# A change to a kernel

A Trainium2 kernel in raw Bass. Each change is traced through the code before it is run; then its result is given, and at the end why.

## The inputs

From the reference program:

~~~python
D_MODEL = 1024
BATCH = 1
SEQ = 512
DEPTH = 2
GRID_W = 64
CTX_LEN = 256
N_MIXERS = 2
N_CONV_LAYERS = (DEPTH + 1) // 2
N_ATTN_LAYERS = DEPTH // 2
CONV_WIDTH = 31
HEAD_DIM = 64
N_HEADS = D_MODEL // HEAD_DIM
N_KV_HEADS = N_HEADS // 4
GQA_GROUP = N_HEADS // N_KV_HEADS
QKV_DIM = (N_HEADS + 2 * N_KV_HEADS) * HEAD_DIM
WINDOW = 128
BLOCK = 128
ROPE_BASE = 10000.0
D_FF = 2816
FFN_CONV_WIDTH = 3
EPS = 1e-6
NEG = -1e30
DEPTH_2 = 1
MIX_WIDTH = D_MODEL
ATTN_HEADS = 6
ATTN_KV_HEADS = 2
ATTN_GROUP = ATTN_HEADS // ATTN_KV_HEADS
ATTN_WIDTH = ATTN_HEADS * HEAD_DIM
ATTN_KV_WIDTH = ATTN_KV_HEADS * HEAD_DIM
BLOCK_Q = 128
N_BUCKETS = 32
MAX_EXACT = N_BUCKETS // 2
MAX_DISTANCE = WINDOW
RWKV_HEADS = 6
RWKV_HEAD_DIM = 64
RWKV_WIDTH = RWKV_HEADS * RWKV_HEAD_DIM
D_DECAY_LORA = 32
D_AAA_LORA = 32
D_MV_LORA = 16
D_GATE_LORA = 64
RWKV_SHIFT_COLS = 3 * RWKV_WIDTH + D_DECAY_LORA + D_AAA_LORA + D_GATE_LORA
MEM_TOKENS = 256
MEM_HEADS = 4
CONV_WIDTH_2 = 3
def setup_inputs(seed=0):
    out = dict(first_inputs(seed))
    for name, value in second_inputs(seed + 1).items():
        if name != "x":
            out[name + "_2"] = value
    return out
def setup_inputs(seed=0):
    import zlib
    import numpy as np
    out = dict(_drawn_inputs(seed))
    spreads = {}
    factors = {'norm1_g': 3.09,
     'conv_b_pw1': 8.0,
     'conv_b_dw': 4.605,
     'conv_ln_g': 2.749,
     'conv_ln_b': 7.936,
     'conv_b_pw2': 4.519,
     'attn_sink': 64.0,
     'ffn_b_dw': 4.151,
     'attn_q_norm_2': 5.678,
     'attn_k_norm_2': 5.225,
     'attn_sinks_2': 41.488,
     'rwkv_w2_2': 8.394,
     'rwkv_k_k_2': 26.946,
     'rwkv_ln_b_2': 33.91,
     'mem_norm_g_2': 6.989,
     'mem_q_norm_2': 8.0,
     'mem_k_norm_2': 8.0,
     'conv_b_2': 11.91,
     'rel_bias_2': 4.381,
     'rwkv_a2_2': 3.026,
     'rwkv_k_a_2': 4.545,
     'rwkv_ln_w_2': 6.387,
     'ffn_norm_g_2': 2.743}
    for name, (base, spread) in spreads.items():
        noise = np.random.default_rng([zlib.crc32(name.encode()), seed]).standard_normal(out[name].shape)
        drawn = base * np.exp(spread * noise) if base else spread * noise
        out[name] = jnp.asarray(drawn.astype(out[name].dtype))
    for name, factor in factors.items():
        out[name] = (out[name] * factor).astype(out[name].dtype)
    return out
~~~

## The kernel

This version passes the check below. Parts that the changes do not touch are left out, as marked.

~~~python
from contextlib import ExitStack
import concourse.bass as bass
from concourse import mybir
import numpy as np
P = 128
D = 1024
KD = D // P
SEQ = 512
CTX = 256
TOK = SEQ + CTX
DFF = 2816
FT = DFF // P
# ... lines 13 to 32 left out
def done(n):
    return n + LEAD
# ... lines 35 to 58 left out
Q0, ROWS_OF, _q = {}, {}, 0
ROWS_AT = []
for _name, _chunks, _rows in STREAMS:
    Q0[_name], ROWS_OF[_name] = _q, _rows
# ... lines 63 to 71 left out
def constants():
# ... lines 73 to 93 left out
    before = np.where(k >= q, 0.0, NEG).astype(np.float32)
    after = np.where(k <= q, 0.0, NEG).astype(np.float32)
    first = np.concatenate([rot, low, high, cos, sin, before, after], 1)
# ... lines 97 to 143 left out
        self.raw = at("raw", r_raw, [2, HALF * P])
        self.w_hi = at("w_hi", r_whi, [2, HALF * P], F32R)
        r_wlo = region(2 * w)
        self.w_lo = at("w_lo", r_wlo, [2, HALF * P], F32R)
# ... lines 148 to 290 left out
    def sem(self, name, counting=True):
        return self.ctx.enter_context(self.nc.semaphore(name))
# ... lines 293 to 312 left out
def build_in(nc, ctx, A, out, stop):
    M = Program(nc, ctx, A)
    sem = M.sem
# ... lines 316 to 320 left out
    s_ada = [sem(f"s_ada{i}", False) for i in range(ADA_FIRST)]
    s_mod = [sem(f"s_mod{i}", False) for i in range(4)]
    s_modt = sem("s_modt", False)
    s_ring = [sem(f"s_ring{i}", False) for i in range(4)]
    s_kf = sem("s_kf", False)
    s_mem = sem("s_mem", False)
# ... lines 327 to 332 stand in the diff
    start_t = sem("start_t")
    start_c = sem("start_c")
    zero_ready = sem("zero_ready")
    sc_ready = sem("sc_ready")
    mod_rows = sem("mod_rows")
    mod_t = sem("mod_t")
    mod_ready = sem("mod_ready")
    sq_ready = sem("sq_ready")
    sq_used = sem("sq_used")
    stat_ready = sem("stat_ready")
    rms_ready = sem("rms_ready")
    rstd_ready = sem("rstd_ready")
    t_ready = sem("t_ready")
    y_ready = sem("y_ready")
    x_ready = sem("x_ready")
    h_ready = sem("h_ready")
    half_tile = sem("half_tile")
    half_h = sem("half_h")
    half_stat = sem("half_stat")
    half_sd = sem("half_sd")
    half_rt = sem("half_rt")
    half_back = sem("half_back")
    half_t = sem("half_t")
    half_y = sem("half_y")
    half_x = sem("half_x")
# ... lines 358 to 361 left out
    v_ready = sem("v_ready")
    tap_done = sem("tap_done")
# ... lines 364 to 366 left out
    cv_cent = sem("cv_cent")
# ... lines 368 to 370 left out
    ln_rt = sem("ln_rt")
# ... lines 372 to 402 left out
    order = ["start", "ada", "n10", "pw1", "ln", "pw2", "n20", "ffn0", "n11", "qkv", "attn", "wo",
             "n21", "ffn1", "final", "mix", "w_in", "mixers", "w_out", "ffn2_norm", "ffn2"]
    if stop:
        order = order[:order.index(stop) + 1]
    streams_of = {"pw1": ["pw1"], "pw2": ["pw2"], "qkv": ["qkv"], "wo": ["wo"],
# ... lines 408 to 414 left out
    w_src = {"pw1": rows(A["conv_w_pw1"][0], 8), "pw2": rows(A["conv_w_pw2"][0], 8),
             "qkv": rows(A["attn_w_qkv"][0], 8), "wo": rows(A["attn_w_o"][0], 8),
# ... lines 417 to 432 left out
    def load_stream(sp, name):
        K, q0 = ROWS_OF[name], Q0[name]
        n, full = N_CHUNKS[name], N_CHUNKS[name] // 4
        def one(it, u):
            slot = (q0 + u) % 2
            c = column(name, it, u)
            if not isinstance(c, int):
                c = sp.snap(c)
            sp.wait_ge(lo_ready, done(q0 + 4 * it + u - 1))
            sp.dma_start(M.raw[:, slot, 0:K * P].rearrange("p (k c) -> p k c", c=P),
                         w_src[name][:, :, bass.ds(c, P)]).then_inc(s_raw[slot], 16)
        if full >= 2 and name not in ("qkv", "w_in"):
# ... lines 445 to 449 left out
        for i in range(4 * full, n):
            if name == "qkv" and i == 2:
                sp.wait_ge(tile_done, done(Q0["qkv"]))
# ... lines 453 to 456 left out
    def low_stream(pool, name, first=0, last=None):
        K, q0 = ROWS_OF[name], Q0[name]
        n, full = N_CHUNKS[name], N_CHUNKS[name] // 4
        def one(it, u):
            slot = (q0 + u) % 2
            pool.wait_ge(hi_ready, done(q0 + 4 * it + u + 1))
            pool.tensor_tensor(M.w_lo[:, slot, 0:K * P], M.raw[:, slot, 0:K * P],
                               M.w_hi[:, slot, 0:K * P].bitcast(F32), ALU.subtract).then_inc(lo_ready, 1)
        if last is not None:
            for i in range(first, last):
                one(i // 4, i % 4)
            return
        if full >= 2:
            with pool.Fori(0, full) as it:
                for u in range(4):
                    one(it, u)
        else:
            full = 0
# ... lines 475 to 484 stand in the diff
            pool.tensor_tensor(M.w_lo[:, slot, 0:K * P], M.raw[:, slot, 0:K * P],
                               M.w_hi[:, slot, 0:K * P].bitcast(F32), ALU.subtract).then_inc(lo_ready, 1)
    def high(act, name, it, u):
        q0 = Q0[name]
        if isinstance(it, int):
            q = q0 + 4 * it + u + 2
            if q >= q_end:
                return
            K = ROWS_AT[q]
        else:
            K = ROWS_OF[name]
        slot = (q0 + u) % 2
        act.wait_ge(s_raw[slot], raw_count(q0, it, u + 2))
        act.wait_ge(tile_done, done(q0 + 4 * it + u + 1))
        act.activation(M.w_hi[:, slot, 0:K * P], M.raw[:, slot, 0:K * P], ACT.Copy).then_inc(hi_ready, 1)
    def high_first(act):
        for q in range(min(2, q_end)):
            act.wait_ge(s_raw[q], 16)
            act.activation(M.w_hi[:, q, 0:ROWS_AT[q] * P], M.raw[:, q, 0:ROWS_AT[q] * P], ACT.Copy)\
                .then_inc(hi_ready, 1)
# ... lines 505 to 510 left out
    def tile_products(pe, name, u, t0, tn, k, at=None, ends=None):
        K, q0 = ROWS_OF[name], Q0[name]
        slot, pair = (q0 + u) % 2, PW1_PAIR[u] if name == "pw1" else (q0 + u) % 4
        hi, lo = moved(name)
        wh = M.w_hi[:, slot, k * P:(k + 1) * P]
        wl = M.w_lo[:, slot, k * P:(k + 1) * P]
        at = t0 if at is None else at
        o = M.pair(pair, at, at + tn)
        first, last = ends or (k == 0, k == K - 1)
        pe.matmul(o, wh, hi[:, k, t0:t0 + tn], start=first, stop=False)
        pe.matmul(o, wh, lo[:, k, t0:t0 + tn], start=False, stop=False)
        return pe.matmul(o, wl, hi[:, k, t0:t0 + tn], start=False, stop=last)
    def chunk_start(pe, name, it, u):
        q0 = Q0[name]
        pe.wait_ge(lo_ready, done(q0 + 4 * it + u + 1))
        if name == "pw1" and u % 2 == 0:
            pe.wait_ge(gate_ready, done(2 * it + u // 2))
        else:
            pe.wait_ge(evac, done(q0 + 4 * it + u - 3))
    def products(pe, name, it, u, segs, from_g=0):
        chunk_start(pe, name, it, u)
        for n, (t0, tn) in enumerate(segs):
            for k in range(ROWS_OF[name]):
                if from_g and n == 0 and u == 0 and isinstance(it, int) and it == 0:
                    pe.wait_ge(g_ready, done(from_g - HALF + k + 1))
                mm = tile_products(pe, name, u, t0, tn, k)
        mm.then_inc(tile_done, 1)
    LAG = 3
    def first_two(pe, name, segs, norm, between=None):
        for step in range(KD + LAG):
            for u, k in ((0, step), (1, step - LAG)):
                if not 0 <= k < KD:
                    continue
                if k == 0:
                    chunk_start(pe, name, 0, u)
                if u == 0 and isinstance(norm, Deferred):
                    pe.wait_ge(norm.x, done(k + 1))
                elif u == 0:
                    pe.wait_ge(x_ready, done(8 * NN[norm] + k + 1))
                for t0, tn in segs:
                    mm = tile_products(pe, name, u, t0, tn, k)
                if k == KD - 1:
# ... lines 553 to 579 stand in the diff
        for m, part in ((6, 0), (7, 0), (6, 1), (7, 1)):
            t0, t1 = PARTS[norm][part]
            if part == 0:
                chunk_start(pe, name, 1, m - 4)
            for k in range(ROWS_OF[name]):
                if (m, part) == (7, 1) and k == at[0]:
# ... lines 586 to 588 left out
                mm = tile_products(pe, name, m - 4, t0, t1 - t0, k, part_cols(norm, part)[0])
            mm.then_inc(tile_done if part else half_tile, 1)
# ... lines 591 to 602 left out
    def first_two_down(pe, name, segs, from_g):
        for u, ks in ((0, range(0, HALF - 1)), (1, range(0, 5)), (0, (HALF - 1,)), (1, range(5, HALF))):
            if ks[0] == 0:
                chunk_start(pe, name, 0, u)
            for k in ks:
                if u == 0:
                    pe.wait_ge(g_ready, done(from_g - HALF + k + 1))
                for t0, tn in segs:
                    mm = tile_products(pe, name, u, t0, tn, k)
            if ks[-1] == HALF - 1:
                mm.then_inc(tile_done, 1)
    def stream_pe(pe, name, segs_of, from_g=0, norm=None, between=None):
        woven = norm or name in ("down00", "down01")
        if norm in SPLIT:
            first_two_halves(pe, name, norm, 2)
        elif norm:
            first_two(pe, name, segs_of(0, 0), norm, between)
        elif woven:
            first_two_down(pe, name, segs_of(0, 0), from_g)
        for it, u in peeled_chunks(pe, N_CHUNKS[name]) if woven else chunks(pe, N_CHUNKS[name]):
            if woven and isinstance(it, int) and it == 0 and u < 2:
                continue
            if name in EARLY and isinstance(it, int) and 4 * it + u >= 6:
                continue
# ... lines 627 to 629 left out
    def start_sp(sp):
        sp.dma_start(M.kb[:, :], A["k_base"]).then_inc(s_kb, 16)
        sp.wait_ge(zero_ready, done(1))
        for name, r in PARAM_ROWS:
            src = A[name]
            if name.endswith("norm_2") and r == 1:
# ... lines 636 to 639 left out
                continue
# ... lines 641 to 668 left out
    def pw1_sp(sp):
        def w(i):
# ... lines 671 to 673 left out
            if i >= 2:
                sp.wait_ge(lo_ready, done(q0 + i - 1))
            c = column("pw1", i // 4, i % 4)
            sp.dma_start(M.raw[:, (q0 + i) % 2, 0:KD * P].rearrange("p (k c) -> p k c", c=P),
# ... lines 678 to 688 left out
        sp.wait_ge(x_ready, done(8))
# ... lines 690 to 787 left out
    def mods_back_act(act):
        for i in range(4):
            act.wait_ge(s_mod[i], 64 * written(MOD_GROUPS + i))
        act.wait_ge(v_ready, done(7))
# ... lines 792 to 794 left out
    def taps_pe(pe, j):
        pe.wait_ge(v_ready, done(j + 1))
# ... lines 797 to 803 left out
    def pw1_pe(pe):
# ... lines 805 to 810 left out
        first, second, third = pairs_of(0)
# ... lines 812 to 836 left out
    def ada_dve(dve):
# ... lines 838 to 841 left out
        dve.drain().then_inc(mod_ready, 1)
    def ada_rest_dve(dve):
# ... lines 844 to 853 left out
        dve.drain().then_inc(mod_ready, 1)
# ... lines 855 to 867 left out
    def norm_source(eng, name, k):
        if name == "ln":
            eng.wait_ge(cv_cent, done(k + 1))
# ... lines 871 to 878 left out
    def norm_pe(pe, name):
        i, pair, w = NN[name], norm_pair(name), NORM_W[name]
        pe.wait_ge(evac, done(NORM_Q[name]))
        pe.wait_ge(sq_used, done(7 * i + 7))
        for t0, tn in (BOTH if w == TOK else LAT):
# ... lines 884 to 886 left out
    SPLIT = ["n20", "n11", "n21"]
# ... lines 888 to 894 left out
        t0, t1 = PARTS[norm][part]
# ... lines 896 to 899 left out
        part = PIECES[n][1]
        return (0, NORM_W[name]) if part is None else PARTS[name][part]
    def wait_h(eng, name, k, part):
        if part == 0 and k >= 6:
            eng.wait_ge(half_h, done(2 * SPLIT.index(name) + k - 5))
        else:
            eng.wait_ge(h_ready, done(H[NORM_H[name]] - 8 + k + 1))
    def square_act(act, name, n):
        before = sums_before(name)
        t0, t1 = piece_cols(name, n)
# ... lines 910 to 915 left out
        if n == 0:
            act.wait_ge(x_ready, done(8 * NN[name]))
# ... lines 918 to 921 left out
        if n >= 3:
            act.wait_ge(sq_used, done(before + n - 2))
        dst = M.n_sq[:, n % 2, t0:t1] if n else M.n_t[:, 0, t0:t1]
        act.activation(dst, src, ACT.Square).then_inc(sq_ready, 1)
    def add_square_dve(dve, name, n):
        if n == 0:
            return
        t0, t1 = piece_cols(name, n)
        dve.wait_ge(sq_ready, done(squares_before(name) + n + 1))
        if n > 1:
            dve.wait_ge(sq_used, done(sums_before(name) + n - 1))
        dve.tensor_tensor(M.n_t[:, 0, t0:t1], M.n_sq[:, n % 2, t0:t1], M.n_t[:, 0, t0:t1], ALU.add).then_inc(sq_used, 1)
    def half_sums(pe, norm, part):
        t0, t1 = PARTS[norm][part]
        nb, q = (t1 - t0) // P, NORM_Q[norm]
        pe.wait_ge(sq_used, done(sums_before(norm) + (7, 9)[part]))
        pe.wait_ge(evac, done(q - 3 + part))
# ... lines 939 to 944 left out
        t0, t1 = PARTS[norm][part]
        return M.gate[0:(t1 - t0) // P, which, SEQ + part * P:SEQ + (part + 1) * P]
    def half_root_act(act, norm, part):
        t0, t1 = PARTS[norm][part]
        nb, q = (t1 - t0) // P, NORM_Q[norm]
        act.wait_ge(half_stat, done(2 * SPLIT.index(norm) + part + 1))
        act.activation(half_row(norm, part, 1), M.pair((q + part) % 4, SEQ, SEQ + P)[0:nb, :], ACT.Sqrt, scale=1.0 / D,
                       bias=M.one[0:nb, 0:1]).then_inc(half_sd, 1)
    def half_root_dve(dve, norm, part):
        dve.wait_ge(half_sd, done(2 * SPLIT.index(norm) + part + 1))
        dve.reciprocal(half_row(norm, part, 0), half_row(norm, part, 1)).then_inc(half_rt, 1)
    def half_roots(pe, norm, part):
        t0, t1 = PARTS[norm][part]
        nb = (t1 - t0) // P
        at = part_cols(norm, part)[0]
        pe.wait_ge(half_rt, done(2 * SPLIT.index(norm) + part + 1))
        if part == 0:
            pe.wait_ge(half_h, done(2 * SPLIT.index(norm) + 1))
        else:
            pe.wait_ge(evac, done(NORM_Q[norm] - 1))
# ... lines 965 to 969 left out
        t0, t1 = PARTS[norm][0]
# ... lines 971 to 973 left out
    def half_times_dve(dve, norm, k):
        t0, t1 = PARTS[norm][0]
        ni = SPLIT.index(norm)
        a, b = part_cols(norm, 0)
        if k == 0:
            dve.wait_ge(half_back, done(2 * ni + 1))
        wait_h(dve, norm, k, 0)
        if k >= 2:
            dve.wait_ge(half_x, done(8 * ni + k - 1))
        dve.scalar_tensor_tensor(out=half_ps(norm, k), in0=M.h[:, k, t0:t1], scalar=half_scale(norm, 0, k)[0],
                                 in1=M.pair(norm_pair(norm), a, b), op0=ALU.mult, op1=ALU.mult).then_inc(half_t, 1)
    def half_low_dve(dve, norm, k):
        t0, t1 = PARTS[norm][0]
        ni = SPLIT.index(norm)
        dve.wait_ge(half_y, done(8 * ni + k + 1))
        dve.scalar_tensor_tensor(out=M.x_lo[:, k, t0:t1], in0=half_ps(norm, k), scalar=half_scale(norm, 0, k)[1],
                                 in1=M.x_hi[:, k, t0:t1].bitcast(F32), op0=ALU.add, op1=ALU.subtract).then_inc(half_x, 1)
    def half_high_act(act, norm, k):
        t0, t1 = PARTS[norm][0]
        act.wait_ge(half_t, done(8 * SPLIT.index(norm) + k + 1))
# ... lines 994 to 996 left out
        t0, t1 = PARTS[norm][1]
        return M.n_t[:, 1, t0:t1]
    def rest_tile(norm, k):
        t0, t1 = PARTS[norm][1]
        return M.n_y[:, k % 2, 0:t1 - t0]
    def rest_root_act(act, norm):
        act.wait_ge(half_back, done(2 * SPLIT.index(norm) + 2))
        a, b = part_cols(norm, 1)
        act.activation(rest_root(norm), M.pair(norm_pair(norm), a, b), ACT.Copy).then_inc(rest_r, 1)
    def rest_high_act(act, norm, k):
        t0, t1 = PARTS[norm][1]
        act.wait_ge(rest_t, done(8 * SPLIT.index(norm) + k + 1))
        if k >= 2:
            act.wait_ge(x_ready, done(8 * NN[norm] + k - 1))
        scale, shift = half_scale(norm, 1, k)
        act.activation(M.n_y[:, k % 2, t0:t1], rest_tile(norm, k), ACT.Identity, scale=scale, bias=shift)
        act.drain()
        act.activation(M.x_hi[:, k, t0:t1], M.n_y[:, k % 2, t0:t1], ACT.Copy).then_inc(rest_y, 1)
    def rest_pool(pool, norm):
        t0, t1 = PARTS[norm][1]
        ni = SPLIT.index(norm)
        def low(k):
            pool.wait_ge(rest_y, done(8 * ni + k + 1))
            pool.tensor_tensor(M.x_lo[:, k, t0:t1], M.n_y[:, k % 2, t0:t1], M.x_hi[:, k, t0:t1].bitcast(F32),
                               ALU.subtract).then_inc(x_ready, 1)
        pool.wait_ge(rest_r, done(ni + 1))
        for k in range(KD):
            wait_h(pool, norm, k, 1)
# ... lines 1025 to 1030 stand in the diff
        own(6)
        square_act(act, norm, 5)
        own(7)
        square_act(act, norm, 6)
        square_act(act, norm, 7)
        own(8)
# ... lines 1037 to 1042 left out
        half_high_act(act, norm, 1)
        half_root_act(act, norm, 1)
        high(act, stream, 1, 3)
        half_high_act(act, norm, 2)
        rest_root_act(act, norm)
        half_high_act(act, norm, 3)
# ... lines 1049 to 1055 stand in the diff
        own(6)
        add_square_dve(dve, norm, 5)
        own(7)
        add_square_dve(dve, norm, 6)
        add_square_dve(dve, norm, 7)
        own(8)
        half_root_dve(dve, norm, 0)
        add_square_dve(dve, norm, 8)
        for k in range(KD):
            half_times_dve(dve, norm, k)
            if k == 0:
                own(9)
                add_square_dve(dve, norm, 9)
                continue
# ... lines 1070 to 1108 left out
    def parts_act(act, X, k):
        t0, t1 = X.cols
        if X is MEMO:
            act.wait_ge(mem_ready, done(k + 1))
        else:
            act.wait_ge(h_ready, done(H["down11" if X is MIX else "w_out"] - 8 + k + 1))
        if k == 0 and X is FFN2:
            V_S.after(act, "lo3")
        elif k == 0:
            act.wait_ge(tile_done, done(Q0["down11"]))
# ... lines 1119 to 1126 left out
    def parts_dve(dve, X, k):
        t0, t1 = X.cols
        dve.wait_ge(X.high, done(k + 1))
        dve.scalar_tensor_tensor(out=X.lo[:, k, :], in0=M.h[:, k, t0:t1], scalar=X.gain(k),
                                 in1=X.hi[:, k, :].bitcast(F32), op0=ALU.mult, op1=ALU.subtract).then_inc(X.x, 1)
# ... lines 1132 to 1145 left out
    def memo_stats_pe(pe):
        pe.wait_ge(MEMO.sum, done(7))
        pe.wait_ge(evac, done(Q0["mem_kv"] - 1))
        pe.matmul(memo_ps(), ones, M.n_t[:, 0, SEQ:TOK], start=True, stop=True).then_inc(mix_stat, 1)
    def mix_stats_pe(pe):
        pe.wait_ge(MIX.sum, done(7))
        pe.wait_ge(mix_sd, done(1))
        pe.wait_ge(evac, done(Q0["w_in"]))
# ... lines 1154 to 1184 left out
    def norm_act(act, name):
# ... lines 1186 to 1197 left out
        if name == "n10":
# ... lines 1199 to 1201 left out
            act.wait_ge(mod_ready, done(1))
        for k in range(KD):
            act.wait_ge(t_ready, done(8 * i + k + 1))
            if k >= 2:
                act.wait_ge(x_ready, done(8 * i + k - 1))
            elif name != "ln":
                act.wait_ge(rstd_ready, done(i + (i < 2)))
# ... lines 1209 to 1215 left out
    def norm_dve(dve, name):
# ... lines 1217 to 1219 left out
        else:
# ... lines 1221 to 1224 left out
            dve.reciprocal(M.pair(pair, 0, w), M.n_y[:, 0, 0:w]).then_inc(rstd_ready, 1)
            dve.wait_ge(rstd_ready, done(i + (i < 2)))
        if name == "n10":
            ada_dve(dve)
        def low(k):
            dve.wait_ge(y_ready, done(8 * i + k + 1))
            dve.tensor_tensor(M.x_lo[:, k, 0:w], M.n_y[:, k % 2, 0:w], M.x_hi[:, k, 0:w].bitcast(F32),
                              ALU.subtract).then_inc(x_ready, 1)
        for k in range(KD):
            src = norm_source(dve, name, k)
            dve.tensor_tensor(M.n_t[:, k % 2, 0:w], M.pair(pair, 0, w), src, ALU.mult).then_inc(t_ready, 1)
# ... lines 1236 to 1238 left out
    def prime(eng, sems):
        for s_ in sems:
            eng.drain().then_inc(s_, LEAD)
# ... lines 1242 to 1257 left out
    def finish_pe(pe):
        pe.wait_ge(h_ready, done(H[h_count[order[-1]]]))
        pe.wait_ge(evac, done(q_end))
        pe.wait_ge(x_ready, done(8 * sum(st in NN for st in order)))
# ... lines 1262 to 1274 left out
    M.rows_out_t = rows_out
# ... lines 1276 to 1280 left out
    DVE_TAPS = TAPS - PE_TAPS - POOL_TAPS
    NEXT_AT = 12
    def pw1_dve(dve):
        q0 = Q0["pw1"]
        cw = COL["conv_w_dw"]
        def gated(j):
            dve.wait_ge(tile_done, done(q0 + 2 * j + 2))
# ... lines 1288 to 1292 left out
            ins.then_inc(v_ready, 1)
        dve.wait_ge(zero_ready, done(3))
        gated(0)
        for j in range(8):
            dve.wait_ge(v_ready, done(j + 1))
            dve.wait_ge(pe_taps, done(j + 1))
            for i in range(DVE_TAPS):
# ... lines 1300 to 1302 left out
                for n, (t0, t1, at) in enumerate(((0, SEQ, VLAT), (SEQ, TOK, VCTX))):
# ... lines 1304 to 1306 left out
                    step = (2 * DVE_TAPS + 1) * j + 2 * i + n
                    if i:
                        dve.wait_ge(tap_done, done(step - 1))
                    dve.scalar_tensor_tensor(out=o, in0=src, scalar=w, in1=o, op0=ALU.mult, op1=ALU.add)\
                        .then_inc(tap_done, 1)
            dve.wait_ge(tap_done, done((2 * DVE_TAPS + 1) * (j + 1) - 1))
            dve.wait_ge(pool_tap, done(SUMS * (j + 1)))
            dve.tensor_tensor(M.pair(j % 2), M.pc[:, j % 2, :], M.pair(j % 2), ALU.add).then_inc(tap_done, 1)
    SUMS = POOL_TAPS - 1
    def tap_act(act, j, n):
        m = SUMS * j + n - 1
        if n == 0:
            act.wait_ge(v_ready, done(j + 1))
            if j >= 2:
                act.wait_ge(tap_done, done((2 * DVE_TAPS + 1) * (j - 1)))
# ... lines 1322 to 1326 left out
        for t0, t1, at in ((0, SEQ, VLAT), (SEQ, TOK, VCTX)):
# ... lines 1328 to 1337 left out
    def pw1_act(act):
        groups = 0
        def sigmoid(j):
            act.wait_ge(tile_done, done(Q0["pw1"] + 2 * j + 1))
            if j >= 2:
                act.wait_ge(v_ready, done(j - 1))
# ... lines 1344 to 1376 left out
    def copy_conv(act, j):
        pair = j % 2
        act.wait_ge(tap_done, done((2 * DVE_TAPS + 1) * (j + 1)))
        act.activation(M.cv[:, j, :], M.pair(pair), ACT.Identity, bias=M.col("conv_b_dw", j)).then_inc(cv_ready, 1)
        act.wait_ge(cv_ready, done(j + 1))
        act.drain().then_inc(evac, 2)
    def mean_pe(pe):
        pair = Q0["pw2"] % 4
        pe.wait_ge(evac, done(Q0["pw2"] - 4))
# ... lines 1386 to 1395 left out
    def ln_pe(pe):
        i = NN["ln"]
        pe.wait_ge(evac, done(NORM_Q["ln"]))
        for k in range(KD):
# ... lines 1400 to 1403 left out
            mm.then_inc(sq_used if k < KD - 1 else stat_ready, 1)
        pe.wait_ge(ln_rt, done(1))
# ... lines 1406 to 1409 left out
    def ln_square_act(act, k):
        i = NN["ln"]
        if k == 0:
            act.wait_ge(x_ready, done(8 * i))
        act.wait_ge(cv_cent, done(k + 1))
        if k >= 2:
            act.wait_ge(sq_used, done(7 * i + k - 1))
# ... lines 1417 to 1420 left out
    def ln_root_dve(dve):
        dve.wait_ge(ln_sd, done(1))
        dve.reciprocal(ln_row(0), ln_row(1)).then_inc(ln_rt, 1)
# ... lines 1424 to 1449 left out
    def mean_dve(dve):
        pair = Q0["pw2"] % 4
        dve.wait_ge(mu_ready, done(1))
        for k in range(KD):
            dve.scalar_tensor_tensor(out=M.cv[:, k, :], in0=M.pair(pair), scalar=-1.0 / D, in1=M.cv[:, k, :],
                                     op0=ALU.mult, op1=ALU.add).then_inc(cv_cent, 1)
    def pw2_act(act):
        q0 = Q0["pw2"]
# ... lines 1458 to 1463 left out
        def piece(n):
            m, part = PIECES[n]
            if part:
                act.wait_ge(tile_done, done(q0 + m + 1))
# ... lines 1468 to 1470 left out
        for m in range(6):
            high(act, "pw2", m // 4, m % 4)
            act.wait_ge(tile_done, done(q0 + m + 1))
# ... lines 1474 to 1477 left out
    def pw2_dve(dve):
        q0 = Q0["pw2"]
        def piece(n):
# ... lines 1481 to 1484 left out
            if part:
                ins.then_inc(evac, 1)
            dve.drain().then_inc(h_ready if part else half_h, 1)
        for m in range(6):
            dve.wait_ge(f_res, done(m + 1))
            dve.tensor_tensor(M.h[:, m, :], M.pair((q0 + m) % 4), M.h[:, m, :], ALU.add).then_inc(evac, 1)
            dve.drain().then_inc(h_ready, 1)
# ... lines 1492 to 1501 left out
    def up_act(act, b, hf, w):
        name = f"up{b}{hf}"
        q0, g0 = Q0[name], HALF * (2 * b + hf)
        zero_tap = SHIFTS[b].index(0)
        for i in range(2 * HALF):
            it, u = i // 4, i % 4
            if u % 2 == 0:
                high(act, name, it, u)
                continue
            j, slot = 2 * it + u // 2, u // 2
# ... lines 1512 to 1515 left out
            else:
                act.wait_ge(tile_done, done(q0 + 4 * it + u + 1))
            for t, pr, dst in ((0, pa, M.f_a), (1, pb, M.f_b)):
                ins = act.activation(dst[:, slot, 0:w], M.pair(pr, 0, w), ACT.Identity,
# ... lines 1520 to 1522 left out
            act.wait_ge(taps_ready, done(g + 1))
            act.activation(M.pair(pa, 0, w), M.f_a[:, slot, 0:w], ACT.Silu).then_inc(silu_ready, 1)
            act.wait_ge(prod_ready, done(g + 1))
            g_hi = M.g2_hi if b == 2 else M.g_hi
            act.activation(g_hi[:, bass.ds(j, 1), 0:w], M.pair(pb, 0, w), ACT.Copy).then_inc(ghi_ready, 1)
    def up_dve(dve, b, hf, w):
# ... lines 1529 to 1534 stand in the diff
                o = M.pair((q0 + u) % 4, 0, w)
                dve.wait_ge(tile_done, done(q0 + 4 * it + u + 1))
                ins = dve.tensor_tensor(o, o, M.rt[:, :], ALU.mult)
                if u % 2:
                    ins.then_inc(scaled, 1)
            if u % 2 == 0:
                continue
            j, slot = 2 * it + u // 2, u // 2
# ... lines 1543 to 1545 left out
            for n, tap in enumerate(t for t in range(3) if SHIFTS[b][t]):
# ... lines 1547 to 1549 left out
                for t, pr, dst in ((0, pa, M.f_a), (1, pb, M.f_b)):
                    for t0, t1 in segs:
                        o0, o1 = (t0 - sh, t1) if sh < 0 else (t0, t1 - sh)
                        ins = dve.scalar_tensor_tensor(
                            out=dst[:, slot, o0:o1], in0=M.pair(pr, o0 + sh, o1 + sh),
                            scalar=ffn_cols(b, tap, t, hf, j), in1=dst[:, slot, o0:o1],
# ... lines 1556 to 1558 left out
            dve.tensor_tensor(M.pair(pb, 0, w), M.pair(pa, 0, w), M.f_b[:, slot, 0:w], ALU.mult)\
                .then_inc(prod_ready, 1)
            dve.wait_ge(ghi_ready, done(g + 1))
            dve.tensor_tensor(g_lo[:, bass.ds(j, 1), 0:w], M.pair(pb, 0, w),
                              g_hi[:, bass.ds(j, 1), 0:w].bitcast(F32), ALU.subtract).then_inc(g_ready, 1)
            dve.drain().then_inc(evac, 2)
    def plain_high(act, name):
        for it, u in chunks(act, N_CHUNKS[name]):
# ... lines 1567 to 1571 left out
            if isinstance(it, int):
                early_act(act, name, 4 * it + u)
        early_act(act, name, 8)
    def piece_dve(dve, name, n, gain):
        m, part = PIECES[n]
        norm, q0 = EARLY[name], Q0[name]
        t0, t1 = PARTS[norm][part]
        a, b = part_cols(norm, part)
        if part:
            dve.wait_ge(tile_done, done(q0 + m + 1))
        else:
            dve.wait_ge(half_tile, done(2 * SPLIT.index(norm) + m - 5))
        o = M.h[:, m, t0:t1]
        dve.scalar_tensor_tensor(out=o, in0=M.pair((q0 + m) % 4, a, b), scalar=gain, in1=o, op0=ALU.mult, op1=ALU.add)
        if part:
            dve.drain().then_inc(evac, 1)
        dve.drain().then_inc(h_ready if part else half_h, 1)
    def down_dve(dve, b, hf, w):
        name = f"down{b}{hf}"
        q0 = Q0[name]
# ... lines 1592 to 1594 left out
        for m in range(8):
# ... lines 1596 to 1598 left out
            dve.wait_ge(tile_done, done(q0 + m + 1))
# ... lines 1600 to 1607 left out
            dve.drain().then_inc(evac, 1)
            dve.drain().then_inc(h_ready, 1)
# ... lines 1610 to 1646 left out
    def att_pe(pe, X):
# ... lines 1648 to 1655 left out
        def turn(u):
            x = X.units[u]
            pe.wait_ge(att_n, done(X.u0 + u + 1))
            for m, (k0, nk, _) in enumerate(x.parts):
                j = X.piece[u] + m
                if j >= 3:
                    eng, count = X.pieces[j - 3]
                    if eng == "A":
                        pe.wait_ge(att_ea, done(X.ea0 + count))
                    else:
                        pe.wait_ge(att_ed, done(X.ed0 + count))
# ... lines 1667 to 1670 left out
        def values(g, half):
# ... lines 1672 to 1678 left out
            for o, v, rhs, first, last in todo[half * len(todo) // 2:(half + 1) * len(todo) // 2]:
                mm = pe.matmul(o, v, rhs, start=first, stop=last, skip_group_check=True)
# ... lines 1681 to 1692 left out
    def bring_out(eng, copy, X, u, which, turned, brought):
        x, g = X.units[u], X.group_of[u]
        for m, (k0, nk, by) in enumerate(x.parts):
            if by != which:
                continue
# ... lines 1698 to 1704 left out
    def att_dve(dve, X):
# ... lines 1706 to 1726 left out
        def low(g):
            grp = X.groups[g]
            dve.wait_ge(att_h, done(X.g0 + g + 1))
            dve.tensor_tensor(grp.lo, grp.acc, grp.hi.bitcast(F32), ALU.subtract).then_inc(att_x, 1)
# ... lines 1731 to 1767 left out
    def qkv_segs(it, u):
        return LAT if not isinstance(it, int) or 4 * it + u < 8 else BOTH
    def qkv_act(act):
        q0 = Q0["qkv"]
# ... lines 1772 to 1774 left out
            act.activation(M.q2[HD:P, n, 1, :], rope_ps(n)[HD:P, :], ACT.Copy).then_inc(q_hi, 1)
        for n in range(12):
            high(act, "qkv", n // 4, n % 4)
            act.wait_ge(tile_done, done(q0 + n + 1))
            pr = (q0 + n) % 4
            if n < 8:
# ... lines 1781 to 1786 stand in the diff
            if n == 4:
                act.wait_ge(s_kf, 16)
                act.activation(M.fr[:, 0:2 * P], M.kb[:, 0:2 * P], ACT.Copy)
                act.activation(M.fr[:, 2 * P:4 * P], M.kf[:, kf_mask:kf_mask + 2 * P], ACT.Copy).then_inc(fr_ready, 1)
            if 2 <= n < 10:
# ... lines 1792 to 1794 left out
    def rope_ps(n):
        return M.pair((Q0["qkv"] + n) % 4, SEQ, 2 * SEQ)
    def qkv_pe(pe):
        q0 = Q0["qkv"]
# ... lines 1799 to 1803 left out
        def rotate(n):
            pe.wait_ge(evac, done(q0 + n + 1))
# ... lines 1806 to 1808 left out
        first_two_halves(pe, "qkv", "n11", 1)
        pe.wait_ge(s_kf, 16)
        for n in range(12):
            if n >= 8:
                rope_free(n - 4)
            if n == 8:
                pe.wait_ge(x_ready, done(8 * (NN["n11"] + 1)))
            if n >= 2:
                products(pe, "qkv", n // 4, n % 4, qkv_segs(n // 4, n % 4))
            if n == 2:
                pe.wait_ge(half_sd, done(2 * SPLIT.index("n11") + 2))
            if n == 3:
                pe.wait_ge(rest_r, done(SPLIT.index("n11") + 1))
# ... lines 1822 to 1827 stand in the diff
            dve.tensor_tensor(M.q2[HD:P, n, 0, :], rope_ps(n)[0:HD, :], M.q2[0:HD, n, 0, :].bitcast(F32), ALU.subtract)
            dve.tensor_tensor(M.q2[0:HD, n, 1, :], rope_ps(n)[HD:P, :], M.q2[HD:P, n, 1, :].bitcast(F32),
                              ALU.subtract).then_inc(q_lo, 1)
        for n, x in enumerate(rope_tiles()):
            dve.wait_ge(evac, done(Q0["qkv"] + n + 1))
            dve.tensor_tensor(M.gate[:, n % 2, 0:SEQ], x, kf_cos, ALU.mult)
# ... lines 1834 to 1845 left out
    def prep_pe(pe):
        pe.wait_ge(evac, done(Q0["wo"]))
# ... lines 1848 to 1874 left out
    def prep_dve(dve):
        for g in range(4):
            dve.wait_ge(turn_c, done(g + 1 + g // 2))
            dve.tensor_tensor(M.k_lo[:, g, :], M.pair(DUP_PAIR[g]), M.k_hi[:, g, :].bitcast(F32), ALU.subtract)\
                .then_inc(k_lo, 1)
    def groups1():
        eye_r = M.fr[:, 0:P]
        before, after = M.fr[:, 2 * P:3 * P], M.fr[:, 3 * P:4 * P]
        out_ = []
        for g in range(4):
            for i in range(4):
# ... lines 1886 to 1904 left out
                def products(pt, g=g, tiles=list(range(lo, hi + 1)) + [4, 5]):
# ... lines 1906 to 1926 left out
    def wo_dve(dve):
        q0 = Q0["wo"]
# ... lines 1929 to 1931 left out
        for m in range(6):
            dve.wait_ge(tile_done, done(q0 + m + 1))
            o = M.h[:, m, 0:SEQ]
            dve.scalar_tensor_tensor(out=o, in0=M.pair((q0 + m) % 4, 0, SEQ), scalar=M.mods[:, 48 + 16 + m, 0:1],
                                     in1=o, op0=ALU.mult, op1=ALU.add).then_inc(evac, 1)
            dve.drain().then_inc(h_ready, 1)
            early_dve(dve, "wo", m)
        tail_dve(dve, "wo", piece)
    class Steps:
        def __init__(self, name, names):
            self.sem, self.names, self.next = sem(name), names, 0
        def after(self, eng, name):
            eng.wait_ge(self.sem, done(self.names.index(name) + 1))
# ... lines 1945 to 2000 left out
    def tables_act(act):
        act.wait_ge(tile_done, done(Q0["mem_kv"]))
# ... lines 2003 to 2012 left out
    def mem_load_act(act):
        act.wait_ge(x_ready, done(8 * (NN["n21"] + 1)))
# ... lines 2015 to 2033 left out
    def head_square(act, j):
        i = HEADS[j]
        x, w, _, _ = head_tile(i)
        act.wait_ge(evac, done(Q0["w_in"] + i + 1 if i < 6 else Q0["mem_kv"] + i - 5))
# ... lines 2038 to 2084 left out
        q0 = Q0["w_in"]
# ... lines 2086 to 2184 left out
    def w_in_dve(dve):
        q0 = Q0["w_in"]
# ... lines 2187 to 2189 left out
        for u in range(4):
            dve.wait_ge(tile_done, done(Q0["mem_kv"] + u + 1))
            dve.tensor_tensor(M.mkv[:, u, :], M.pair((Q0["mem_kv"] + u) % 4, SEQ, TOK), M.rm[:, :], ALU.mult)\
                .then_inc(evac, 1)
        mix_stats_dve(dve)
        def add_previous(p):
            c = W_IN_ORDER[p]
            S_S.after(dve, f"os{p}")
            dve.scalar_tensor_tensor(out=M.pj[:, c, 1:SEQ], in0=M.pair((q0 + p) % 4, 0, SEQ - 1),
                                     scalar=M.col("rwkv_mu_2", c - 5), in1=M.pj[:, c, 1:SEQ], op0=ALU.mult, op1=ALU.add)\
                .then_inc(evac, 1)
        for p in range(17):
            dve.wait_ge(tile_done, done(q0 + p + 1))
            o = M.pair((q0 + p) % 4, 0, SEQ)
            if p < SHIFTED_AT:
                dve.tensor_tensor(M.pj[:, W_IN_ORDER[p], :], o, M.rt0[:, :], ALU.mult).then_inc(evac, 1)
# ... lines 2206 to 2242 left out
    def groups2():
        out_ = []
        for i in range(4):
# ... lines 2246 to 2259 left out
            def products(pt, tiles=list(range(lo, i + 1))):
                pt4 = pt.rearrange("p (t r k) -> p t r k", r=6, k=P)
                for g in (0, 1):
                    for n, t in enumerate(tiles):
                        for a in (0, 1):
                            first = 3 * g + (g + a) % 2
                            count = 2 if first + 2 < 3 * g + 3 else 1
# ... lines 2267 to 2349 left out
    def rw_pre_act(act):
        act.wait_ge(evac, done(Q0["w_out"]))
# ... lines 2352 to 2472 left out
    def rw_pre_pool(pool):
        pool.wait_ge(evac, done(Q0["w_out"]))
# ... lines 2475 to 2643 left out
    def w_out_part(pe, u_, ks):
# ... lines 2645 to 2648 left out
        if ks == LATE:
            mm.then_inc(tile_done, 1)
# ... lines 2651 to 2706 left out
        for step in (deviation, turned, high_part):
# ... lines 2708 to 2795 left out
        for step in (variance, normed, gated, low_part):
            step(3)
    def w_out_dve(dve):
        q0 = Q0["w_out"]
# ... lines 2800 to 2803 left out
        for m in range(8):
# ... lines 2805 to 2807 left out
            dve.wait_ge(tile_done, done(q0 + m + 1))
            o = M.h[:, m, 0:SEQ]
            dve.tensor_tensor(o, M.pair((q0 + m) % 4, 0, SEQ), o, ALU.add).then_inc(evac, 1)
            dve.drain().then_inc(h_ready, 1)
            early_dve(dve, "w_out", m)
        early_dve(dve, "w_out", 8)
    M.n_param_dma = count_param_dmas()
# ... lines 2815 to 2827 left out
    def _(pool):
        prime(pool, [rest_t, P_S.sem, lo_ready, zero_ready, diag_ready, pool_tap, tap_prod])
# ... lines 2830 to 2845 left out
        for name in used_streams:
# ... lines 2847 to 2851 left out
            if name == "w_out":
# ... lines 2853 to 2859 left out
                continue
            if name == "pw1":
                pw1_pool(pool)
            elif name != "pw2":
                low_stream(pool, name)
    @block.scalar
    def _(act):
        prime(act, [mod_rows, hi_ready, start_c, sc_ready, sq_ready, rms_ready, ln_sd, half_sd, half_y, rest_r, rest_y, y_ready, gate_ready, cv_ready,
# ... lines 2868 to 2873 left out
        for st in order:
# ... lines 2875 to 2890 left out
            if st == "pw1":
                pw1_act(act)
                act.wait_ge(mod_ready, done(2))
            if st == "pw2":
                pw2_act(act)
            if st == "qkv":
# ... lines 2897 to 2908 left out
    def _(pe):
        prime(pe, [ln_back, half_tile, half_stat, half_back, pe_taps, mod_t, tile_done, ada_used, start_t, stat_ready, mu_ready, mem_t, out_t, mix_stat, ffn2_stat, rope_r, turn_t, att_s, att_t, att_o, T_S.sem])
        start_pe(pe)
        for st in order:
# ... lines 2913 to 2917 left out
            elif st in NN and st != "ln" and st not in SPLIT:
# ... lines 2919 to 2921 left out
            if st == "mixers":
                pe.wait_ge(evac, done(Q0["w_out"]))
# ... lines 2924 to 2934 left out
            if st == "qkv":
# ... lines 2936 to 2945 left out
                    stream_pe(pe, f"up{b}{hf}", lambda it, u: segs, norm=None if hf else ["n20", "n21", FFN2][b],
                              between=(lambda: ffn2_stats_pe(pe)) if b == 2 else None)
                    if (b, hf) == (1, 1):
                        down11_pe(pe)
                    else:
                        stream_pe(pe, f"down{b}{hf}", lambda it, u: segs, from_g=HALF * (2 * b + hf + 1))
        finish_pe(pe)
    @block.vector
    def _(dve):
        prime(dve, [ln_rt, half_h, half_rt, half_t, half_x, sq_used, evac, mod_ready, rstd_ready, t_ready, x_ready, h_ready, v_ready, tap_done, cv_cent,
                    taps_ready, prod_ready, g_ready, out_c, MIX.x, MIX.sum, MEMO.x, MEMO.sum, FFN2.x, FFN2.sum,
                    mix_t, scaled, rope_c, q_sum, q_lo, k_lo, att_m, att_n, att_ed, att_x, V_S.sem])
        dve.wait_ge(start_c, done(3 + KD))
        dve.drain().then_inc(h_ready, 8)
        for st in order:
            if st == "ln":
                mean_dve(dve)
            if st in NN and st not in SPLIT:
                norm_dve(dve, st)
# ... lines 2965 to 2977 left out
            if st == "qkv":
# ... lines 2979 to 2999 left out
def kernel(**inputs):
# ... lines 3001 to 3007 left out
    for name, a in list(given.items()) + list(constants().items()):
# ... lines 3009 to 3014 left out
~~~

## The check

Each version is built for the chip and then run in the instruction-level simulator with its race detector on. The run must end, and the outputs must be finite and agree with the reference within bounds. A version can fail by a data race, a semaphore race, a deadlock, NaN or inf, wrong values, a read of memory that it has not written, or a refusal by the build. The simulator fills memory that was never written with NaN and refuses most reads of bytes that still belong to an earlier tile.

## Change 1, to the kernel above

~~~diff
--- before.py
+++ after.py
@@ -327,6 +327,7 @@
     s_out = sem("s_out", False)
     hi_ready = sem("hi_ready")
     lo_ready = sem("lo_ready")
+    third_lo = sem("third_lo")
     tile_done = sem("tile_done")
     evac = sem("evac")
     ada_used = sem("ada_used")
@@ -475,10 +476,21 @@
         for i in range(4 * full, n):
             one(i // 4, i % 4)
     AFTER = {"up00": "n20", "qkv": "n11", "up10": "n21"}
+    def third_low(dve, name):
+        K, q0 = ROWS_OF[name], Q0[name]
+        slot = q0 % 2
+        dve.wait_ge(hi_ready, done(q0 + 3))
+        dve.tensor_tensor(M.w_lo[:, slot, 0:K * P], M.raw[:, slot, 0:K * P],
+                          M.w_hi[:, slot, 0:K * P].bitcast(F32), ALU.subtract).then_inc(third_lo, 1)
+    def third_taken(pool, name):
+        pool.wait_ge(third_lo, done(list(AFTER).index(name) + 1))
+        pool.drain().then_inc(lo_ready, 1)
     def low_rest(pool, name):
         K, q0 = ROWS_OF[name], Q0[name]
         for it, u in peeled_chunks(pool, N_CHUNKS[name]):
-            if isinstance(it, int) and it == 0 and u < 2:
+            if isinstance(it, int) and it == 0 and u < 3:
+                if u == 2 and name != "qkv":
+                    third_taken(pool, name)
                 continue
             slot = (q0 + u) % 2
             pool.wait_ge(hi_ready, done(q0 + 4 * it + u + 1))
@@ -553,27 +565,29 @@
                     mm.then_inc(tile_done, 1)
                     if u == 0 and between:
                         between()
-    HALF_LAG = 3
+    def half_steps(part):
+        if part == 0:
+            lag = 3
+            return [(u, k) for step in range(KD + lag) for u, k in ((0, step), (1, step - lag)) if 0 <= k < KD]
+        first = [(0, k) for k in range(5)] + [(1, 0), (1, 1), (0, 5), (1, 2), (1, 3), (0, 6), (1, 4), (0, 7)]
+        return first + [(1, k) for k in range(5, KD)]
     def first_two_halves(pe, name, norm, count):
         i, ni = NN[norm], SPLIT.index(norm)
         for part, (t0, t1) in enumerate(PARTS[norm][:count]):
-            for step in range(KD + HALF_LAG):
-                if part == 0 and step == 0:
+            for u, k in half_steps(part):
+                if (part, u, k) == (0, 0, 0):
                     half_sums(pe, norm, 1)
-                if part == 0 and step == 2:
+                if (part, u, k) == (0, 0, 2):
                     half_roots(pe, norm, 1)
-                for u, k in ((0, step), (1, step - HALF_LAG)):
-                    if not 0 <= k < KD:
-                        continue
-                    if k == 0 and part == 0:
-                        chunk_start(pe, name, 0, u)
-                    if u == 0 and part == 0:
-                        pe.wait_ge(half_x, done(8 * ni + k + 1))
-                    elif u == 0:
-                        pe.wait_ge(x_ready, done(8 * i + k + 1))
-                    mm = tile_products(pe, name, u, t0, t1 - t0, k)
-                    if k == KD - 1 and part == count - 1:
-                        mm.then_inc(tile_done, 1)
+                if k == 0 and part == 0:
+                    chunk_start(pe, name, 0, u)
+                if u == 0 and part == 0:
+                    pe.wait_ge(half_x, done(8 * ni + k + 1))
+                elif u == 0:
+                    pe.wait_ge(x_ready, done(8 * i + k + 1))
+                mm = tile_products(pe, name, u, t0, t1 - t0, k)
+                if k == KD - 1 and part == count - 1:
+                    mm.then_inc(tile_done, 1)
     def last_two_halves(pe, name):
         norm = EARLY[name]
         at = {"pw2": (2, 7), "down01": (0, 5), "wo": (0, 5)}[name]
@@ -1025,6 +1039,8 @@
             pool.tensor_tensor(rest_tile(norm, k), M.h[:, k, t0:t1], rest_root(norm), ALU.mult).then_inc(rest_t, 1)
             if k:
                 low(k - 1)
+            if k == 6 and norm == "n11":
+                third_taken(pool, "qkv")
         low(KD - 1)
     def tail_act(act, stream, own):
         norm = EARLY[stream]
@@ -1049,7 +1065,7 @@
         for k in range(4, KD):
             half_high_act(act, norm, k)
             rest_high_act(act, norm, k - 4)
-        for k in range(4, KD):
+        for k in range(4, KD if norm != "n11" else 5):
             rest_high_act(act, norm, k)
     def tail_dve(dve, stream, own):
         norm = EARLY[stream]
@@ -1529,6 +1545,8 @@
         name = f"up{b}{hf}"
         q0, g0 = Q0[name], HALF * (2 * b + hf)
         segs = [(0, SEQ)] + ([(SEQ, TOK)] if w == TOK else [])
+        if name in AFTER:
+            third_low(dve, name)
         g_hi, g_lo = (M.g2_hi, M.g2_lo) if b == 2 else (M.g_hi, M.g_lo)
         for it, u in chunks(dve, 2 * HALF):
             if b == 2:
@@ -1781,6 +1799,9 @@
                 if n >= 4:
                     act.wait_ge(q_sum, done(n - 3))
                 act.activation(M.qs[:, n % 4, :], M.pair(pr, 0, SEQ), ACT.Copy).then_inc(evac, 1)
+                if n == 0:
+                    for k in range(5, KD):
+                        rest_high_act(act, "n11", k)
             else:
                 dst = (M.k_ if n < 10 else M.v_)[:, n % 2, :]
                 act.activation(dst, M.pair(pr), ACT.Copy).then_inc(evac, 1)
@@ -1822,6 +1843,7 @@
             if 1 <= n <= 10:
                 rotate(n - 1)
     def qkv_dve(dve):
+        third_low(dve, "qkv")
         dve.wait_ge(s_kf, 16)
         def low(n):
             dve.wait_ge(q_hi, done(n + 1))
~~~

### Trace

1. The hunks in order.
 - Program set-up: `third_lo = sem("third_lo")`, a new counting semaphore.
 - Stream helpers: `third_low` on VectorE writes `M.w_lo[:, q0 % 2, ...]` from `M.raw` and `M.w_hi` and increments `third_lo`. `third_taken` on GpSimd waits on `third_lo`, then increments `lo_ready` from a drain. `low_rest` now skips u = 2, calling `third_taken` there unless the stream is qkv.
 - `first_two_halves`: the order of (u, k) comes from `half_steps`; `HALF_LAG` is removed.
 - `rest_pool`: `third_taken(pool, "qkv")` after k = 6 for n11.
 - `tail_act`: for n11 the last loop ends at k = 4.
 - `up_dve`: `third_low` first, for names in `AFTER`.
 - `qkv_act`: `rest_high_act` for k = 5, 6, 7 after n = 0.
 - `qkv_dve`: `third_low` first.

2. `third_lo`: who increments it, and to what value? The convention is `def done(n): return n + LEAD`. A counting semaphore therefore starts with an offset, given by `prime`: `eng.drain().then_inc(s_, LEAD)` for each semaphore in a list. Each engine primes the semaphores it increments. The VectorE list is printed whole, from `ln_rt, half_h, half_rt` to `att_ed, att_x, V_S.sem`, and `third_lo` is not in it. The PE and GpSimd lists are printed whole and lack it as well. The ScalarE list is partly left out, but no hunk touches it and the name did not exist before this change, so the hidden part cannot name it. The increments are then only the `then_inc(third_lo, 1)` in `third_low`.

3. Is LEAD above zero? Its value is in left-out lines. Printed waits reach below zero without it: `pe.wait_ge(evac, done(q0 + 4 * it + u - 3))` in the first stream at u = 1 is done(-2) when q0 = 0, and `lo_ready` is awaited at `done(q0 + 4 * it + u - 1)`, which is done(-1) for the first chunk. Priming long lists by LEAD has a purpose only if LEAD is at least 1, and these waits point to 2 or more.

4. First use, stream up00 with norm n20. `list(AFTER).index("up00") + 1` is 1, so GpSimd waits for `third_lo` >= 1 + LEAD. VectorE runs `third_low` once at the start of `up_dve` for up00, so `third_lo` becomes 1. Could another increment arrive while GpSimd waits? The next is in `qkv_dve`, giving 2, then up10, giving 3; both come after up00 on the same VectorE stream. VectorE first has to finish up00, whose loop waits for up-stream products through `tile_done`.

5. Does up00 get past its third chunk without GpSimd? PE runs chunks 0 and 1 in `first_two_halves`. Chunk 2 is met at `chunk_start`: `pe.wait_ge(lo_ready, done(q0 + 3))`. For this stream `lo_ready` count q0 + 3 now comes only from `third_taken`'s drain, which sits behind the unmet wait. PE stops there, VectorE stops awaiting the products of chunks 2 and 3, ScalarE stops likewise, and `third_lo` stays at 1 against at least 2. This is a closed wait with no schedule that escapes it.

6. Is VectorE's increment itself reachable? `third_low` waits for `hi_ready` at done(q0 + 3). That count comes from `high(act, name, 0, 0)`, which waits for `s_raw` and for `tile_done` at done(q0 + 1), the end of chunk 0. Chunk 0 needs `half_x` and `x_ready`, which VectorE and GpSimd give before reaching these lines. It is reachable, so the stop is the missing offset and nothing earlier.

7. `third_low` operands: `raw`, `w_hi` and `w_lo` are the same SBUF views that GpSimd subtracted before, legal for VectorE. The slot is q0 % 2, that of chunk 2. Overwriting `w_lo` there needs chunk 0's PE reads to be over; `hi_ready` at q0 + 3 follows `tile_done` at q0 + 1 on ScalarE. The reload of `raw` waits for `lo_ready`, which follows `third_lo`. That order holds on paper.

8. `half_steps`: part 0 gives the old order with lag 3. Part 1 runs (0,0)..(0,4), (1,0), (1,1), (0,5), (1,2), (1,3), (0,6), (1,4), (0,7), (1,5)..(1,7). Every (1, k) follows (0, k), so the `x_ready` wait covers it, and k = 0 and k = 7 stay first and last per chunk, which keeps start and stop. `half_sums` and `half_roots` stay before (0,0) and (0,2) of part 0. Whether a left-out line still uses `HALF_LAG` is not shown.

9. The qkv move: ScalarE's k = 5, 6, 7 follow `high(act, "qkv", 0, 0)` and the n = 0 copy. These need chunk 0 of qkv, which with count 1 takes only part 0, hence `half_x`. GpSimd at k = 6 passes `low(5)` on `rest_y` 6, then awaits `third_lo`, while k = 7's `rest_t` is already queued after it. VectorE's `third_low` needs only `hi_ready`, so the move brings no cycle of its own; the same unprimed count would bind here too, if reached.

10. Weighing: the move to VectorE is ordered as to data, and the new PE order is sound. The new semaphore is awaited with the LEAD offset but never given that offset. At up00, GpSimd waits for 1 + LEAD with only 1 ever arriving, and PE, ScalarE and VectorE queue up behind it. This is certain on every schedule provided LEAD is positive, as the printed waits indicate. The forecast is a hang in the first feed-forward block.

Verdict before the run: it deadlocks (chance of passing: 4 in 100).

### Result

The version deadlocked.

~~~text
DeadlockException: Deadlock detected!
simulate(): machine quiescent with 5 timeline(s) still parked — deadlock:
  Core 0: PL waits for DVE, DVE waits for ACT, ACT waits for SP, SP waits for PL.
  The program has branches, so an instruction said to be still to come may never run.
  Core 0: PL is stuck at I-1386 (Drain, just before kernel.py:497): third_lo (Sem127) is 1 and must be >= 9. DVE I-17925 (TensorTensor, kernel.py:483) would add 1, but comes 191 instructions after I-20632, where DVE is stuck; 1 more instruction would add to it.
  Core 0: DVE is stuck at I-20632 (FusedRegOps, just before kernel.py:1571): mid_ready (Sem172) is 9 and must be >= 10. ACT I-2776 (Activation, kernel.py:1535) would add 1, but comes 3 instructions after I-2772, where ACT is stuck; 64 more instructions would add to it.
  Core 0: ACT is stuck at I-2772 (EventSemaphore, just before kernel.py:511): s_raw0 (Sem103) is 224 and must be >= 240. SP I-375 (DMACopy, kernel.py:443) adds 16 on each pass of its loop, and SP is stuck in that loop at I-20537; 50 more instructions would add to it.
  Core 0: SP is stuck at I-20537 (FusedRegOps, just before kernel.py:443): lo_ready (Sem126) is 34 and must be >= 35. PL I-1386 (Drain, just before kernel.py:497) would add 1, but PL is stuck at it; 98 more instructions would add to it.
  Core 0: PE is stuck at I-7988 (EventSemaphore, just before kernel.py:532): lo_ready (Sem126) is 34 and must be >= 35. PL I-1386 (Drain, just before kernel.py:497) would add 1, but PL is stuck at it; 98 more instructions would add to it.
~~~

## Trying a fix

Steps 2, 4 and 5 found this fault: `third_lo` (Sem127) is 1, and the GpSimd drain in `third_taken` needs 9, which is `done(1)` with LEAD 8. A repair can supply the missing LEAD from VectorE, its only incrementing engine, through that engine's `prime` list.

~~~diff
--- before.py
+++ after.py
@@ -2975,5 +2975,5 @@
     @block.vector
     def _(dve):
-        prime(dve, [ln_rt, half_h, half_rt, half_t, half_x, sq_used, evac, mod_ready, rstd_ready, t_ready, x_ready, h_ready, v_ready, tap_done, cv_cent,
+        prime(dve, [third_lo, ln_rt, half_h, half_rt, half_t, half_x, sq_used, evac, mod_ready, rstd_ready, t_ready, x_ready, h_ready, v_ready, tap_done, cv_cent,
                     taps_ready, prod_ready, g_ready, out_c, MIX.x, MIX.sum, MEMO.x, MEMO.sum, FFN2.x, FFN2.sum,
                     mix_t, scaled, rope_c, q_sum, q_lo, k_lo, att_m, att_n, att_ed, att_x, V_S.sem])
~~~

With the offset, the three `third_low` calls bring `third_lo` to 9, 10 and 11, exactly what `third_taken` awaits for up00, qkv and up10. Each later increment is ordered after the earlier wait through `lo_ready` and the PE products. The remaining risk is in qkv, which the hang hid: GpSimd waits at k = 6 while ScalarE's last three parts move behind n = 0. No cycle shows in the printed lines, so a pass is likely. Chance of passing: 85 in 100.

The patched version passed the check.

The run confirms that the missing LEAD was the whole fault: GpSimd gets past `third_taken`, and the qkv move behind the hang passes too; the patched version was not run on a chip. The patch cures the fault, adds no wait and gives up nothing of the change. `third_lo` is the only semaphore that the change adds. No run tested the `half_steps` order or the qkv move alone, so neither is proven by itself.

## Why change 1 failed

The deciding rule comes from the code: a semaphore awaited through `done` must be given LEAD by `prime` before its counts mean anything. Before the change `low_rest` handled the third chunk with `hi_ready` and `lo_ready` alone, both of which are in printed `prime` lists. The wait cannot be met on a chip either; the Trainium skill's page on debugging hangs lists an unsatisfiable semaphore wait as a usual cause.

The trace in hindsight. The forecast was right. Step 2 decided it, with step 4's count.

Step 2's "Each engine primes the semaphores it increments" is false: GpSimd increments `x_ready`, which VectorE primes.

Step 4's "whose loop waits for up-stream products through `tile_done`" is false: the printed wait stands under `if b == 2`, and up00 has b = 0. Step 5's "VectorE stops awaiting the products of chunks 2 and 3, ScalarE stops likewise" is false: they park on `mid_ready` and `s_raw0`.

Step 3's "done(-1) for the first chunk" assumed `load_stream` serves pw1; its caller is left out, and `pw1_sp` waits only `if i >= 2`. Its guess that LEAD is positive is settled: LEAD is 8.

To carry over. When a new semaphore is awaited through an offset helper such as `done`, check that some engine's `prime` list names it, and compare the first awaited value with the increments that can arrive before it.
